# A change to a kernel

A Trainium2 kernel in raw Bass. Each change is traced through the code before it is run; then its result is given, and at the end why.

## The inputs

From the reference program:

~~~python
D_MODEL = 1024
BATCH = 1
SEQ = 2048
DEPTH = 1
CHUNK = 64
Q_BLOCK = 128
EPS = 1e-6
NEG_INF = -1e30
ATT_HEADS = 8
ATT_KV_HEADS = 2
ATT_HEAD_DIM = 64
ATT_Q_WIDTH = ATT_HEADS * ATT_HEAD_DIM
ATT_KV_WIDTH = ATT_KV_HEADS * ATT_HEAD_DIM
IDX_HEADS = 8
IDX_DIM = 32
TOPK_MAX = 256
ROPE_THETA = 500000.0
ROPE_FRACTION = 4
MLSTM_HEADS = 4
MLSTM_HEAD_DIM = 128
MLSTM_WIDTH = MLSTM_HEADS * MLSTM_HEAD_DIM
CONV_WIDTH = 4
N_GROUPS = 4
EXPERTS_PER_GROUP = 8
N_EXPERTS = N_GROUPS * EXPERTS_PER_GROUP
TOP_K_EXPERTS = 2
D_EXPERT = 512
MOE_BLOCK = 128
SPLIT_SIZES = (ATT_Q_WIDTH, ATT_KV_WIDTH, ATT_KV_WIDTH,
               IDX_HEADS * IDX_DIM, IDX_DIM, IDX_HEADS,
               MLSTM_WIDTH, MLSTM_WIDTH, MLSTM_WIDTH, MLSTM_WIDTH,
               MLSTM_HEADS, MLSTM_HEADS,
               D_MODEL, D_MODEL)
D_IN_PROJ = sum(SPLIT_SIZES)
kernel_name = 'hybrid_dsa_mlstm_hmoe_block'
~~~

The reference program's inputs, by name, type and shape:

~~~text
x: float32 [1, 2048, 1024]
positions: int32 [1, 2048]
g_norm_mix: float32 [1, 1024]
w_in: float32 [1, 1024, 5168]
g_q_att: float32 [1, 64]
g_k_att: float32 [1, 64]
w_conv_mlstm: float32 [1, 4, 1024]
b_conv_mlstm: float32 [1, 1024]
b_igate: float32 [1, 4]
b_fgate: float32 [1, 4]
g_norm_mlstm_out: float32 [1, 512]
w_proj_att: float32 [1, 512, 1024]
w_proj_mlstm: float32 [1, 512, 1024]
w_out: float32 [1, 1024, 1024]
g_norm_moe: float32 [1, 1024]
w_router_group: float32 [1, 1024, 4]
b_router_group: float32 [1, 4]
w_router_expert: float32 [1, 1024, 32]
b_router_expert: float32 [1, 32]
w_exp_gate: float32 [1, 32, 1024, 512]
w_exp_up: float32 [1, 32, 1024, 512]
w_exp_down: float32 [1, 32, 512, 1024]
~~~

## The kernel

This version passes the check below. Parts that the changes do not touch are left out, as marked.

~~~python
import math
from contextlib import ExitStack
import concourse.bass as bass
from concourse import mybir
import numpy as np
F32 = mybir.dt.float32
F32R = mybir.dt.float32r
BF16 = mybir.dt.bfloat16
I32 = mybir.dt.int32
U32 = mybir.dt.uint32
ALU = mybir.AluOpType
ACT = mybir.ActivationFunctionType
AX = mybir.AxisListType
P = 128
SEQ, DM = 2048, 1024
NT = SEQ // P
KT = DM // P
NCH = SEQ // 512
# ... lines 19 to 25 left out
MH, MD = 4, 128
NG, EG, DE = 4, 8, 512
NE = NG * EG
# ... lines 29 to 36 left out
NBLK = 63
SLOTS = NBLK * P
# ... lines 39 to 41 left out
class Steps:
    def __init__(self, eng, sem):
        self.eng, self.sem, self.done, self.at, self.k = eng, sem, 0, 0, 0
    def __call__(self, ins):
        ins.then_inc(self.sem, 1)
        self.k += 1
        self.eng.wait_ge(self.sem, self.at + (self.done + self.k))
    def body(self, at):
        self.at, self.k = at, 0
    def end(self, trips, per):
        assert self.k == per, (self.k, per)
        self.done, self.at, self.k = self.done + trips * per, 0, 0
class Prog:
# ... lines 55 to 57 left out
        self.kind = scratch_kind
    def sw_sem(self, name, primed=False):
        s = self.nc.alloc_semaphore(name)
        if primed:
            row = self.dram(name + "_row", (P, NT), I32)
            self.nc.gpsimd.dma_start(row, self.i["positions"]).then_inc(s, PRIMED)
            self.nc.gpsimd.wait_ge(s, PRIMED)
        return s
    def semaphores(self, c, prefix="", from_start=""):
        nc, held, first = self.nc, [], from_start.split()
        def release():
            nc.clear_and_free_semaphores(held)
            nc.all_engine_barrier()
        def sem(name):
            held.append(nc.alloc_semaphore(prefix + name))
            if name in first:
                nc.gpsimd.sem_inc(held[-1], START)
            return held[-1]
        c.callback(release)
        return sem
    def dram(self, name, shape, dt=F32):
        kw = {} if self.kind == "Internal" else {"kind": self.kind}
        self.d[name] = self.nc.dram_tensor(name, shape, dt, **kw).ap()
        return self.d[name]
def hold(eng, held):
    eng.sem_inc(held, 1)
# ... lines 84 to 86 left out
    nc.gpsimd.affine_select(out=tile, in_=tile, compare_op=ALU.not_equal, fill=1.0, base=0,
                            pattern=[[-1, P]], channel_multiplier=1).then_inc(sem, 1)
def rope_freqs():
# ... lines 90 to 96 stand in the diff
    ORDER = [4, 5, 6, 7, 0, 1, 2, 3]
    LASTM = NGRP * KT - 1
    with ExitStack() as c:
        sb = lambda n, s, d=F32: c.enter_context(nc.sbuf_tensor("o_" + n, s, d))
        sem = pg.semaphores(c, "o_")
        y_hi, y_lo = sb("y_hi", [P, 8, W], F32R), sb("y_lo", [P, 8, W], F32R)
        YR, REC = sb("y", [P, 4, W]), sb("inverse", [P, 4, W])
        PR = sb("p", [P, 2, 8, P])
        p_hi, p_lo = sb("p_hi", [P, 2, 8, P], F32R), sb("p_lo", [P, 2, 8, P], F32R)
        w_hi, w_lo = sb("w_hi", [P, KT, DM], F32R), sb("w_lo", [P, KT, DM], F32R)
        gt = sb("gate", [P, 2, 2, W])
        m_hi, m_lo = sb("m_hi", [P, KT, W], F32R), sb("m_lo", [P, KT, W], F32R)
        MR = sb("m", [P, 2, W])
        X, XN, XT, SQ = sb("x", [P, 2, DM]), sb("xn", [P, 2, DM]), sb("xT", [P, KT, P]), sb("sq", [P, DM], BF16)
# ... lines 111 to 120 left out
        g_in = [sem(f"gate_in{b}") for b in range(2)]
        w_in = [pg.sw_sem(f"o_w_in{k}") for k in range(2)]
        x_in = [sem(f"x_in{b}") for b in range(2)]
        st1 = [pg.sw_sem(f"x1_stored{b}") for b in range(2)]
        stn = [pg.sw_sem(f"xn_stored{b}") for b in range(2)]
        (consts, setup, sum_in, rec_ok, rec_st, rec_in, n_ok, yh, yl, ph, pl, wh, wl) = (sem(n) for n in (
# ... lines 127 to 132 left out
        def _(sp):
# ... lines 134 to 140 left out
            def gates(u):
# ... lines 142 to 144 left out
                sp.dma_start(gt[:, b, :, :], pg.d["projT"][C_GA:C_GA + 2 * DM, g * W:(g + 1) * W].rearrange("(z r) n -> r z n", z=2)[m * P:(m + 1) * P]
                             ).then_inc(g_in[b], 16)
# ... lines 147 to 162 left out
            def residual(t):
# ... lines 164 to 166 left out
                sp.dma_start(X[:, t % 2, :], i["x"][t * P:(t + 1) * P, :]).then_inc(x_in[t % 2], 16)
# ... lines 168 to 176 left out
            for g in range(NGRP):
                for m in range(KT):
# ... lines 179 to 182 left out
                    if u == 1:
                        sp.dma_start(G[:, :], i["g_norm_moe"].partition_broadcast(P)).then_inc(consts, 16)
                        sp.dma_start(WR[:, :, 0:NG], i["w_router_group"].rearrange("(k p) n -> p k n", p=P)).then_inc(consts, 16)
                        sp.dma_start(WR[:, :, NG:NR], i["w_router_expert"].rearrange("(k p) n -> p k n", p=P)).then_inc(consts, 16)
                        sp.dma_start(BI[:, 0, 0:NG], i["b_router_group"].partition_broadcast(P)).then_inc(consts, 16)
                        sp.dma_start(BI[:, 0, NG:NR], i["b_router_expert"].partition_broadcast(P)).then_inc(consts, 16)
# ... lines 189 to 285 left out
        def _(dve):
# ... lines 287 to 298 left out
            def rows(g, at):
                for x in at:
                    k = ORDER[x]
                    dve.wait_ge(yh, 8 * g + x + 1)
                    raw = REC[:, k, :] if k < 4 else YR[:, k - 4, :]
# ... lines 304 to 324 left out
            def logits(t):
                dve.wait_ge(lg_ps, t + 1)
                v.tensor_copy(LG[:, t, :], pr[:, 0:NR]).then_inc(lg_ok, 1)
            def output(t):
# ... lines 329 to 331 left out
                v.scalar_tensor_tensor(out=X[:, b, :], in0=po[:, :], scalar=0.5, in1=X[:, b, :], op0=ALU.mult, op1=ALU.add).then_inc(x1_ok, 1)
# ... lines 333 to 346 left out
            for g in range(NGRP):
                for m in range(KT):
# ... lines 349 to 353 left out
                    if g == 0:
                        dve.wait_ge(wh, m + 1)
                        v.tensor_tensor(w_lo[:, m, :], X[:, m % 2, :], w_hi[:, m, :].bitcast(F32), ALU.subtract).then_inc(wl, 1)
# ... lines 357 to 371 left out
        def _(pe):
# ... lines 373 to 419 left out
            pe.wait_ge(setup, 2)
# ... lines 421 to 427 left out
            transposes(NT - 1, 0)
            transposes(NT - 1, 1)
# ... lines 430 to 445 stand in the diff
        BE = sb("be", [1, LAST + 1], I32)
        IDN = sb("ident", [P, P])
        psX = c.enter_context(nc.psum_tensor("e_pX", [P, KT, P], F32))
# ... lines 449 to 457 stand in the diff
            nonlocal at
            size = math.prod(shape)
            at += size
            axes = " ".join("abcd"[:len(shape)])
            return room[:, at - size:at].rearrange(f"p ({axes}) -> p {axes}", **dict(zip("abcd", shape)))
        sel, OH, T2 = carve(NT, NG, EG), carve(2, NT, NE), carve(2, NT, NE)
        og, ge, pr4 = (carve(NT, NG) for _ in range(3))
        il, il2, o1, o2, pr8 = (carve(NT, EG) for _ in range(5))
# ... lines 466 to 476 stand in the diff
        hot = XG[:, 0, :].bitcast(BF16)[:, 0:2 * NT * NBLK].rearrange("p (s b) -> p s b", b=NBLK)
        w_in = [sem(f"w{u}") for u in range(NU)]
# ... lines 479 to 488 stand in the diff
                             "hh_ok", "hl_ok", "y_ps", "ya_ok", "yv_ok"))
        ix_ok = sem("ix_ok")
        x_in, y_st = pg.sw_sem("e_x_in"), pg.sw_sem("e_y_st", primed=True)
        block = c.enter_context(nc.Block())
        wg, wu, wd = i["w_exp_gate"], i["w_exp_up"], i["w_exp_down"]
        def blocks_in_use(eng):
            eng.wait_ge(be_ok, 1)
            return (eng.value_load(BE[0:1, USED:USED + 1], min_val=2 * NT, max_val=NBLK),
                    eng.value_load(BE[0:1, LAST:LAST + 1], min_val=2 * NT - 1, max_val=NBLK - 1))
        @block.sync
        def _(sp):
            def load_gate_up(e, cond, last=None):
                for u in range(KT):
                    if last is not None:
                        sp.wait_ge(gl, last * KT + (u + 1))
                        hold(sp, held)
                    sp.dma_start(raw[:, u, 0:DE], wg[bass.ds(e, 1), u * P:(u + 1) * P, :].rearrange("o p n -> (o p) n"), **cond).then_inc(w_in[u], 16)
                    sp.dma_start(raw[:, u, DE:2 * DE], wu[bass.ds(e, 1), u * P:(u + 1) * P, :].rearrange("o p n -> (o p) n"), **cond).then_inc(w_in[u], 16)
            def load_down(e, cond, last=None):
                for k in range(KH):
                    if last is not None:
                        sp.wait_ge(dl, last * KH + (k + 1))
                        hold(sp, held)
                    sp.dma_start(raw[:, KT + k, :], wd[bass.ds(e, 1), k * P:(k + 1) * P, :].rearrange("o p n -> (o p) n"), **cond).then_inc(w_in[KT + k], 16)
# ... lines 513 to 534 stand in the diff
            for k in range(KH):
                sp.wait_ge(w_in[KT + k], 16 * used)
                hold(sp, held)
        @block.gpsimd
        def _(pool):
            g = nc.gpsimd
            g.iota(w4i[:, 0, :], [[-1, NG]], base=NG, channel_multiplier=0)
# ... lines 542 to 544 left out
            g.iota(ci[:, :], [[1, P]], base=0, channel_multiplier=0).then_inc(r_set, 1)
# ... lines 546 to 551 left out
            identity(nc, pool, IDN[:, :], setup)
            pool.wait_ge(hot_ok, 1)
            g.tensor_tensor(in_blk[:, :, 1, :], hot, tf[:, :, :].broadcast_to([P, 2 * NT, NBLK]), ALU.mult).then_inc(blk_ok, 1)
            used, end = blocks_in_use(pool)
            def gather(n, b):
                pool.indirect_dma_start(XG[:, b, :], None, pg.d["xn"], bass.IndirectOffsetOnAxis(ix[:, b:b + 1].bitcast(U32), 0)).then_inc(x_in, 16)
            def indices(n, b):
# ... lines 559 to 605 stand in the diff
            pe.wait_ge(cnt_in, 1)
            nc.tensor.matmul(psY[:, 0:512], lt[:, :], OB[:, :, :].rearrange("p t e -> p (t e)"), start=True, stop=True)
            nc.tensor.matmul(psY[:, 512:1024], ones[:, :], OB[:, :, :].rearrange("p t e -> p (t e)"), start=True, stop=True).then_inc(cnt_ps, 1)
            pe.wait_ge(setup, 2)
            pe.wait_ge(ef_in, 1)
            nc.tensor.matmul(psH[0:1, 0, :], ef[:, :], IDN[:, :], start=True, stop=True).then_inc(ef_ps, 1)
            pe.wait_ge(blk_ok, 2)
# ... lines 613 to 618 left out
            used, end = blocks_in_use(pe)
# ... lines 620 to 625 left out
            def gate_up(n):
                pe.wait_ge(xl_ok, n + 1)
                pe.wait_ge(h_ok, n)
                for k in range(KT):
                    pe.wait_ge(gl, n * KT + (k + 1))
# ... lines 631 to 635 left out
            def hidden_t(n):
                pe.wait_ge(h_ok, n + 1)
# ... lines 638 to 640 left out
            def down(n):
# ... lines 642 to 644 left out
                for k in range(KH):
                    pe.wait_ge(dl, n * KH + (k + 1))
# ... lines 647 to 654 left out
            def next_block(n, b):
                hidden_t(n - 1)
                gate_up(n)
                rows_t(n + 1, b)
                down(n - 1)
            with pe.Fori(0, NBLK // 2) as t:
                n = 2 * t + 1
                with pe.If(n < used):
                    next_block(n, 0)
                    with pe.If(n + 1 < used):
                        next_block(n + 1, 1)
            hidden_t(end)
            down(end)
        @block.scalar
        def _(act):
# ... lines 670 to 672 left out
            nc.scalar.activation(xp[:, :, :], df[:, :, :], ACT.Exp).then_inc(ex_ok, 1)
            for u in range(EARLY):
# ... lines 675 to 681 stand in the diff
                act.wait_ge(gu_ps, n * KT)
                nc.scalar.copy(x_hi[:, :, :], psX[:, :, :]).then_inc(xh_ok, 1)
            def gate_up_weights(n, lo, hi, first=False):
                for u in range(lo, hi):
                    act.wait_ge(w_in[u], 32 * n + 32)
                    if not first:
                        act.wait_ge(gu_ps, (n - 1) * KT + (u + 1))
                    nc.scalar.copy(w_hi[:, u, :], raw[:, u, :]).then_inc(gh, 1)
            def gate(n):
                act.wait_ge(gu_ps, n * KT + KT)
                act.wait_ge(h_ok, n)
                nc.scalar.activation(SG[:, :], psG[:, 0, :], ACT.Silu).then_inc(sg_ok, 1)
            def down_operands(n):
# ... lines 695 to 697 left out
                for k in range(KH):
                    act.wait_ge(w_in[KT + k], 16 * n + 16)
                    nc.scalar.copy(w_hi[:, KT + k, :], raw[:, KT + k, :]).then_inc(dh, 1)
            def result(n):
                act.wait_ge(y_ps, n + 1 + START)
                act.wait_ge(y_st, 16 * n + PRIMED)
                nc.scalar.copy(Y[:, 0:512], psY[:, 0:512]).then_inc(ya_ok, 1)
# ... lines 705 to 711 left out
            def next_block(n):
                down_operands(n - 1)
                gate_up_weights(n + 1, 0, EARLY)
                gate(n)
                rows(n + 1)
                gate_up_weights(n + 1, EARLY, KT)
                result(n - 1)
            with act.Fori(0, NBLK // 2) as t:
                n = 2 * t + 1
                with act.If(n < used):
                    next_block(n)
                    with act.If(n + 1 < used):
# ... lines 724 to 734 stand in the diff
            v = nc.vector
            dve.wait_ge(r_set, 1)
            v.tensor_copy(w4[:, :, :], w4i[:, :, :])
# ... lines 738 to 744 stand in the diff
                n = x.shape[2]
                s(v.tensor_reduce(m[:, :, 0], x, AX.X, ALU.max))
                s(v.tensor_tensor(pri, x, m.broadcast_to([P, NT, n]), ALU.is_equal))
                s(v.tensor_tensor(pri, pri, w.broadcast_to([P, NT, n]), ALU.mult))
                s(v.tensor_reduce(mt[:, :, 0], pri, AX.X, ALU.max))
                s(v.tensor_tensor(hot, pri, mt[:, :, :].broadcast_to([P, NT, n]), ALU.is_equal))
            first_max(groups, gm[:, :, :], og, pr4, w4[:, :, :])
            v.tensor_tensor(ge, groups, gm[:, :, :].broadcast_to([P, NT, NG]), ALU.subtract).then_inc(ex_in, 1)
            s(v.tensor_tensor(sel, LG[:, :, NG:NR].rearrange("p t (g e) -> p t g e", e=EG),
# ... lines 754 to 783 left out
            v.tensor_scalar(le[:, :], be[:, :], pf[:, :], 0.0, ALU.is_le, ALU.add, accum_out=ef[:, :]).then_inc(ef_in, 1)
# ... lines 785 to 792 left out
            v.tensor_tensor(hot, BLf[:, :, :].broadcast_to([P, 2 * NT, NBLK]), cf[:, :, 0:NBLK].broadcast_to([P, 2 * NT, NBLK]), ALU.is_equal).then_inc(hot_ok, 1)
            s(v.scalar_tensor_tensor(out=ROWf[:, :, :], in0=BLf[:, :, :], scalar=-float(P), in1=SLf[:, :, :], op0=ALU.mult, op1=ALU.add))
            for k in range(2):
                part = slice(k * NT, (k + 1) * NT)
                v.tensor_tensor(in_row[:, part, :], ROWf[:, part, :].broadcast_to([P, NT, P]), cf[:, :, :].broadcast_to([P, NT, P]), ALU.is_equal
                                ).then_inc(row_ok, 1)
            dve.wait_ge(ef_ps, 1)
            v.tensor_scalar(BE[:, 0:NBLK], psH[0:1, 0, 0:NBLK], float(NE - 1), None, ALU.min)
# ... lines 801 to 811 stand in the diff
            used, end = blocks_in_use(dve)
            def rows(n):
                dve.wait_ge(xh_ok, n + 1)
                nc.vector.tensor_tensor(x_lo[:, :, :], psX[:, :, :], x_hi[:, :, :].bitcast(F32), ALU.subtract).then_inc(xl_ok, 1)
            def gate_up_weights(n, lo, hi):
# ... lines 817 to 826 stand in the diff
                for k in range(KH):
                    dve.wait_ge(dh, n * KH + (k + 1))
                    nc.vector.tensor_tensor(w_lo[:, KT + k, :], raw[:, KT + k, :], w_hi[:, KT + k, :].bitcast(F32), ALU.subtract).then_inc(dl, 1)
            def result(n):
                dve.wait_ge(y_ps, n + 1 + START)
                dve.wait_ge(y_st, 16 * n + PRIMED)
                nc.vector.tensor_copy(Y[:, 512:], psY[:, 512:]).then_inc(yv_ok, 1)
# ... lines 834 to 866 stand in the diff
    out["b_igate"] = np.repeat(out["b_igate"], NT).reshape(MH * NT, 1)
    out["b_fgate"] = np.repeat(out["b_fgate"], NT).reshape(MH * NT, 1)
    out["w_conv_mlstm"] = np.ascontiguousarray(out["w_conv_mlstm"].reshape(CONV, 2 * MH, P).transpose(2, 0, 1))
    out["b_conv_mlstm"] = np.ascontiguousarray(out["b_conv_mlstm"].reshape(2 * MH, P).T)
# ... lines 871 to 891 left out
        sem = pg.semaphores(c)
        w_v = i["w_in"].rearrange("(k p) n -> p k n", p=P)
        head_operands(pg, c, sem, h_hi, h_lo, w_v, w_raw, w_hi, w_lo)
def head_operands(pg, c, sem, h_hi, h_lo, w_v, w_raw, w_hi, w_lo):
    nc, i = pg.nc, pg.i
    sb = lambda n, s, d=F32: c.enter_context(nc.sbuf_tensor("a_" + n, s, d))
    TAB, CE = sb("tables", [P, 4, SEQ]), sb("expanded", [P, 2, 4, P])
    X, T1, T2, SQ = sb("x", [P, 3, 512]), sb("t1", [P, 2, 512]), sb("t2", [P, 512]), sb("sq", [P, 3, 512])
# ... lines 900 to 908 left out
    (loads, setup, sin_arg, sin_ok, ce_ok, wh_ok, wl_ok, unit_ok, x_ok, ev_ok, t1_ok, rot_ok, t2_ok, aux_ps, aux_ok, y_ok, hi_ok, lo_ok, own_v, own_p) = (
        sem("a_" + n) for n in ("loads", "setup", "sin_arg", "sin_ok", "expanded_ok", "w_hi_ok", "w_lo_ok", "unit_ok", "x_ok", "unit_out_ok", "t1_ok",
# ... lines 911 to 917 left out
    XT = 8
# ... lines 919 to 922 left out
    w_in, consts, ident_ok, eps_ok, table_ok = (sem(n) for n in ("w_in", "p1_consts", "p1_ident", "p1_eps", "p1_table"))
# ... lines 924 to 936 left out
    def _(sp):
        def load(m):
            tile = ORDER[m] if m < HEAD else m
            sp.wait_ge(wl_ok, m)
            sp.dma_start(w_raw[:, :, :], w_v[:, :, tile * P:(tile + 1) * P]).then_inc(w_in, 16)
        def store(u):
            tile, q = ORDER[u // NCH], u % NCH
            if u >= ROPED:
                sp.wait_ge(aux_ok, u + 9)
                sp.dma_start(pg.d["v"][:, 4 * q:4 * q + 4, :, :], T1[:, u % 2, :].rearrange("p (t v d) -> p t v d", v=AKV, d=AD)).then_inc(v_st[u % 2], 16)
                return
            sp.wait_ge(hi_ok, u + 1)
            sp.wait_ge(lo_ok, u + 1)
            for s, part in enumerate((HI, LO)):
                if u < IDX:
                    out = pg.d["iq_parts"][s, (tile - 6) * P:(tile - 5) * P, cols(q)]
                elif u < KEY:
                    out = pg.d["ik_parts"][s, :, cols(q)]
                elif tile == 4:
                    out = pg.d["k_parts"][s, :, cols(q)]
                else:
                    out = pg.d["q_parts"][s, tile * P:(tile + 1) * P, cols(q)]
                rows = ID if IDX <= u < KEY else P
                sp.dma_start(out, part[0:rows, u % 2, :].bitcast(F32)).then_inc(hl_st[u % 2], 16)
# ... lines 961 to 969 left out
        sp.dma_start(w_raw[:, :, :], w_v[:, :, ORDER[0] * P:(ORDER[0] + 1) * P]).then_inc(w_in, 16)
        for t in range(4, XT):
            tokens(t)
        sp.dma_start(pos_i[:, :], i["positions"]).then_inc(loads, 16)
        for b in range(2):
            sp.dma_start(gains[b * AD:(b + 1) * AD, 0:1], i["g_q_att"].rearrange("(d o) -> d o", o=1)).then_inc(loads, 16)
            sp.dma_start(gains[b * AD:(b + 1) * AD, 1:2], i["g_k_att"].rearrange("(d o) -> d o", o=1)).then_inc(loads, 16)
# ... lines 977 to 1178 left out
    def _(dve):
# ... lines 1180 to 1184 left out
        def expand(a):
# ... lines 1186 to 1191 left out
            to = CE[:, a % 2, :, :].rearrange("p t (h d) -> p t h d", d=d)
# ... lines 1193 to 1226 left out
        def turned(t):
            for h, ks in halves(t):
                dve.wait_ge(hi_done, h + 1)
                at = slice(t * P, (t + 1) * P)
                v.tensor_tensor(h_lo[:, ks, at], aux[:, h % 2, :].rearrange("p (k n) -> p k n", n=P), h_hi[:, ks, at].bitcast(F32), ALU.subtract).then_inc(lo_done, 1)
# ... lines 1232 to 1243 left out
        dve.wait_ge(loads, 16 * 5)
# ... lines 1245 to 1251 left out
        A, K, KH, KL = ang[:, :, :], kk[:, :, :], kh[:, :, :], kl[:, :, :]
# ... lines 1253 to 1308 left out
        return min(UNITS * KT, AT_ONCE + int(self.us / self.per))
def tail_and_index(pg, h_hi, h_lo, w_raw, w_hi, w_lo):
# ... lines 1311 to 1317 stand in the diff
        out_t = sb("out", [P, 2, 512])
# ... lines 1319 to 1330 stand in the diff
        mask_st = [pg.sw_sem(f"x_mask_stored{j}") for j in range(4)]
        z_ok, relu_ok, sum_ok, sg_ok, flip_ok, cand_ok, act_cnt, t_ok, back_ok, m_ok, mb_ok, own_s = (sem(n) for n in (
# ... lines 1333 to 1335 left out
        CUM = [S[:, j, 0:SEQ // 2].bitcast(mybir.dt.float16) for j in range(4)]
        SEL = [S[:, j, SEQ // 2:SEQ].bitcast(BF16) for j in range(4)]
        MB = [S[:, j, 0:SEQ // 2].bitcast(BF16) for j in range(4)]
        w_v = i["w_in"].rearrange("(k p) n -> p k n", p=P)
# ... lines 1340 to 1344 left out
        def _(sp):
            def load(m):
                at, w = cols(m)
                if m > READY:
                    sp.wait_ge(wl_ok, m - READY)
                sp.dma_start(w_raw[:, :, 0:w], w_v[:, :, at:at + w]).then_inc(w_in, 16)
            def store(u):
                at, w = cols(u // NCH)
                sp.wait_ge(ev_ok, u + 1)
                sp.dma_start(proj[at:at + w, (u % NCH) * 512:(u % NCH + 1) * 512], out_t[0:w, u % 2, :]).then_inc(stored[u % 2], 16)
            for k in range(4):
                sp.dma_start(IK[k * ID:(k + 1) * ID, :].bitcast(F32), pg.d["ik_parts"][k % 2]).then_inc(loads, 16)
            sp.dma_start(IW[:, :, :], pg.d["iw"]).then_inc(loads, 16)
            for m in range(TAIL):
                store(NCH * m)
                store(NCH * m + 1)
# ... lines 1361 to 1375 stand in the diff
                if x >= 2:
                    pool.wait_ge(z_ok, sum(IH * len(pieces(n)) for n in BLOCKS[:x - 1]))
# ... lines 1378 to 1381 left out
            def store(x, j):
                n = BLOCKS[x]
                pool.wait_ge(mb_ok, x + 1)
                pool.dma_start(mask_d[n][:, 0:width(n)], MB[j][:, 0:width(n)]).then_inc(mask_st[j], 16)
            load(0)
            load(1)
            nc.gpsimd.memset(neg[:, :], NEG)
            nc.gpsimd.memset(onei[:, :], 1)
            for z in (cnt, need, thr):
                nc.gpsimd.memset(z[:, :], 1.0 if z is thr else 0.0)
# ... lines 1392 to 1398 stand in the diff
                    if x + k + 2 < len(BLOCKS):
                        load(x + k + 2)
                for j, _ in quad:
                    store(x, j)
# ... lines 1403 to 1406 left out
        def _(pe):
# ... lines 1408 to 1441 left out
            pe.wait_ge(loads, 80)
# ... lines 1443 to 1464 left out
        def _(act):
            pace, state = Pace(), [0, 0]
            def weights(m):
                w = cols(m)[1]
                act.wait_ge(w_in, 16 * (m - READY) + 16)
                act.wait_ge(unit_ok, NCH * (m - 1))
                nc.scalar.copy(w_hi[:, m % 2, :, 0:w], w_raw[:, :, 0:w]).then_inc(wh_ok, 1)
            def out(u):
                w = cols(u // NCH)[1]
                act.wait_ge(unit_ok, u + 1)
                if u >= 2:
                    act.wait_ge(stored[u % 2], 16 * (u // 2))
# ... lines 1477 to 1492 left out
            act.wait_ge(setup, 1)
            k = x = f = b = e = 0
            for g, quad in enumerate(QUADS):
# ... lines 1496 to 1506 left out
                for j, n in mine:
                    nc.scalar.activation(S[:, j, 0:width(n)], S[:, j, 0:width(n)], ACT.Identity, scale=sg[:, j:j + 1]).then_inc(flip_ok, 1)
# ... lines 1509 to 1640 left out
def attend_and_recur(pg):
# ... lines 1642 to 1646 left out
    RW = MH * NT
# ... lines 1648 to 1655 left out
    at_nm, at_st, at = {0: 0}, {}, 1
# ... lines 1657 to 1680 left out
    with ExitStack() as c:
        sb = lambda n, s, d=F32: c.enter_context(nc.sbuf_tensor("t_" + n, s, d))
        sem = pg.semaphores(c, "t_")
# ... lines 1684 to 1687 left out
        X, MN, WI = sb("m_X", [P, 2, 4, MH, P]), sb("m_MN", [P, 2, MH, P]), sb("m_WI", [P, 2, MH, P])
# ... lines 1689 to 1703 left out
        gF, gI, ge, gl, gb, gd, gc, gM = (sb("g_" + n, [RW, P]) for n in ("F", "I", "e", "l", "b", "d", "cm", "M"))
# ... lines 1705 to 1713 left out
        SQ = T2
# ... lines 1715 to 1720 left out
        setup, idf_ok, idb_ok, row_ok = (sem(n) for n in ("setup", "idf_ok", "idb_ok", "row_ok"))
# ... lines 1722 to 1725 left out
        y_st = [sem(f"y_stored{b}") for b in range(2)]
# ... lines 1727 to 1730 left out
        g_in, c_in, taps = pg.sw_sem("t_g_in"), pg.sw_sem("t_u_in"), sem("u_taps_ok")
        u_in = [sem(f"u_in{b}") for b in range(3)]
        c_st = [sem(f"u_stored{b}") for b in range(3)]
        pad, y0_ok, tap_ok, th_ok, cy_ok = (sem("u_" + n) for n in ("pad", "y0_ok", "tap_ok", "th_ok", "out_ok"))
        x_in = [sem(f"m_x_in{b}") for b in range(2)]
        r_in = [sem(f"m_rows_in{b}") for b in range(2)]
        ym_st = [sem(f"m_stored{b}") for b in range(2)]
        (m_in, m_set, qw_ok, ar_ok, e_ok, s_ps, mp_ok, kw_ok, v_ps, vo_ok, n_ps, n1_ok, sq_ok, cs_ok, u_ps, cn_ok, t1_ok, h_ok, yt_ps, ym_ok) = (
            sem("m_" + n) for n in ("in", "set", "qw_ok", "ar_ok", "e_ok", "s_ps", "pt_ok", "kw_ok", "v_ps", "v_ok", "n_ps", "n1_ok", "sq_ok",
                                    "scaled_ok", "u_ps", "cn_ok", "t1_ok", "h_ok", "y_ps", "ym_ok"))
# ... lines 1741 to 1748 left out
        def _(sp):
# ... lines 1750 to 1767 left out
            def load_chunk(k):
                b, at = k % 2, slice(k * P, (k + 1) * P)
# ... lines 1770 to 1773 left out
            def load_convolved(k):
                b, at = k % 2, slice(k * P, (k + 1) * P)
# ... lines 1776 to 1859 left out
            def store(s):
                n, v = STEPS[s]
                sp.wait_ge(ou_ok, s + 1)
                for k in range(2):
                    sp.dma_start(y_d[k * AD:(k + 1) * AD, 2 * v:2 * v + 2, n * P:(n + 1) * P],
                                 OU[0:AD, s % 2, k::2, :]).then_inc(y_st[s % 2], 16)
                sp.dma_start(sum_d[v * R4:(v + 1) * R4, n * P:(n + 1) * P].rearrange("(o h) n -> o h n", o=1), OU[AD:AD + 1, s % 2, :, :]
                             ).then_inc(y_st[s % 2], 16)
# ... lines 1868 to 2222 left out
        def _(dve):
# ... lines 2224 to 2248 left out
            def side(f):
# ... lines 2250 to 2319 left out
                if k is not None:
# ... lines 2321 to 2323 left out
                    v_.scalar_tensor_tensor(out=KW[:, :, :], in0=B2[:, 1, :].rearrange("p (h n) -> p h n", n=P), scalar=KS_SCALE,
                                            in1=COL[:, 3, :, k:k + 1].broadcast_to([P, MH, P]), op0=ALU.mult, op1=ALU.mult).then_inc(kw_ok, 1)
                k = chunk_at(f, 8)
                if k is not None:
# ... lines 2328 to 2331 left out
                    v_.tensor_reduce(ss[:, :], SQ[:, :, :], AX.X, ALU.add).then_inc(ss_ok, 1)
                k = chunk_at(f, 10)
                if k is not None:
                    dve.wait_ge(sc_ok, k + 1)
                    if k:
                        dve.wait_ge(h_ok, k)
                    v_.tensor_tensor(T1[:, :, :], N1[:, :, 0:MD], sc[:, :].unsqueeze(2).broadcast_to([P, MH, MD]), ALU.mult).then_inc(t1_ok, 1)
# ... lines 2339 to 2366 left out
def build(nc, ins, out):
    pg = Prog(nc, ins)
    pg.out = out
# ... lines 2370 to 2378 left out
    with ExitStack() as c:
        LG, BI = c.enter_context(nc.sbuf_tensor("logits", [P, NT, NG + NE], F32)), c.enter_context(nc.sbuf_tensor("router_bias", [P, 1, NG + NE], F32))
# ... lines 2381 to 2383 left out
def kernel(**inputs):
    import concourse.bacc as bacc
    from concourse.bass_utils import run_bass_kernel_spmd
    nc = bacc.Bacc("TRN2", target_bir_lowering=False, num_devices=1, dynamic_dma_scratch_size=8192)
    arrays, ins = {}, {}
# ... lines 2389 to 2395 stand in the diff
~~~

## The check

Each version is built for the chip and then run in the instruction-level simulator with its race detector on. The run must end, and the outputs must be finite and agree with the reference within bounds. A version can fail by a data race, a semaphore race, a deadlock, NaN or inf, wrong values, a read of memory that it has not written, or a refusal by the build. The simulator fills memory that was never written with NaN and refuses most reads of bytes that still belong to an earlier tile.

## Change 1, to the kernel above

~~~diff
--- before.py
+++ after.py
@@ -90,7 +90,7 @@
     return [float(np.float32(np.float64(ROPE_THETA) ** (-2.0 * j / 16))) for j in range(8)]
 def merge_and_output(pg, LG, BI):
     nc, i = pg.nc, pg.i
-    x1_d, xn_d = pg.dram("x1", (SEQ, DM)), pg.dram("xn", (SEQ, DM))
+    x1_d, xn_d = pg.out, pg.dram("xn", (SEQ, DM))
     rec_d = pg.d["inverse_sums"]
     NR, W, NGRP = NG + NE, 512, SEQ // 512
     TILES = W // P
@@ -430,16 +430,19 @@
             router(NT - 1)
 def route_and_experts(pg, LG, BI):
     nc, i = pg.nc, pg.i
-    yb_d = pg.d["slot_out"]
-    NR, KH, XBUF, YBUF = NG + NE, DE // P, 8, 6
+    gate_d = pg.dram("gates_of_tokens", (SEQ, 4))
+    NR, KH, ROOM = NG + NE, DE // P, 6
     NU = KT + KH
     with ExitStack() as c:
         sb = lambda n, s, d=F32: c.enter_context(nc.sbuf_tensor("e_" + n, s, d))
         sem = pg.semaphores(c, "e_", "y_ps ya_ok yv_ok")
         raw = sb("raw", [P, NU, 1024])
         w_hi, w_lo = sb("w_hi", [P, NU, 1024], F32R), sb("w_lo", [P, NU, 1024], F32R)
-        XG, Y, work = sb("xg", [P, 2, DM]), sb("y", [P, DM]), sb("work", [P, XBUF, DM])
+        XG, Y, work = sb("xg", [P, 2, DM]), sb("y", [P, DM]), sb("work", [P, ROOM, DM])
         IX, IXF, ix = sb("ix", [P, NBLK + 2], I32), sb("ix_f", [P, NBLK]), sb("ix_now", [P, 2], I32)
+        TO, TOF, to, pad = sb("to", [P, NBLK], I32), sb("to_f", [P, NBLK]), sb("to_now", [P, 3], I32), sb("pad", [P, 1])
+        T4, GR = sb("gate_table", [P, NT, 4]), sb("gate_rows", [P, 2, 4])
+        HIT, GT, SLOT = sb("hit", [P, 2, 2]), sb("gate_now", [P, 2, 1]), sb("slot_now", [P, 2, 1])
         x_hi, x_lo = sb("x_hi", [P, KT, P], F32R), sb("x_lo", [P, KT, P], F32R)
         SG, H = sb("sg", [P, DE]), sb("h", [P, DE])
         h_hi, h_lo = sb("h_hi", [P, KH, P], F32R), sb("h_lo", [P, KH, P], F32R)
@@ -449,9 +452,7 @@
         psG = c.enter_context(nc.psum_tensor("e_pG", [P, 2, DE], F32))
         psH = c.enter_context(nc.psum_tensor("e_pH", [P, KH, P], F32))
         psY = c.enter_context(nc.psum_tensor("e_pY", [P, DM], F32))
-        SL, GA = sb("slots", [P, 2, NT], I32), sb("gates", [P, 2, NT])
-        X = [work[:, t, :] for t in range(XBUF)] + [raw[:, u, :] for u in range(KT)]
-        YG = [raw[:, KT + k, :] for k in range(KH)] + [XG[:, b, :] for b in range(2)]
+        GA = sb("gates", [P, 2, NT])
         room = work[:, :, :].rearrange("p a b -> p (a b)")
         at = 0
         def carve(*shape):
@@ -466,11 +467,12 @@
         rank, tot, cum = carve(NT, NE), carve(NT, NE), carve(NT + 1, NE)
         OB, lt, ones = (carve(n // 2).bitcast(BF16) for n in (NT * NE, P, P))
         OB = OB.rearrange("p (t e) -> p t e", e=NE)
-        assert at <= XBUF * DM
+        assert at <= ROOM * DM
         gm, gs, m1, m2, mt, df, xp, dn = (sb(n, [P, NT, 1]) for n in ("gm", "gs", "m1", "m2", "mt", "df", "exp_df", "dn"))
         nb, be, bs, le, ef = sb("nb", [P, NE]), sb("blocks_end", [P, NE]), sb("bs", [P, 1, NE]), sb("le", [P, NE]), sb("ef", [P, 1])
         SLf, BLf, ROWf = (sb(n, [P, 2 * NT, 1]) for n in ("slf", "blf", "rowf"))
         w4i, w8i, ti, pi, ci = sb("w4i", [P, 1, NG], I32), sb("w8i", [P, 1, EG], I32), sb("ti", [P, 2, NT], I32), sb("pi", [P, 1], I32), sb("ci", [P, P], I32)
+        pf1 = sb("pf1", [P, 1])
         w4, w8, tf, pf, cf = sb("w4", [P, 1, NG]), sb("w8", [P, 1, EG]), sb("tf", [P, 2 * NT, 1]), sb("pf", [P, 1]), sb("cf", [P, 1, P])
         in_row = raw[:, KT:KT + 2, :].rearrange("p a b -> p (a b)").bitcast(BF16).rearrange("p (s r) -> p s r", r=P)
         in_blk = raw[:, KT + 2:KT + 4, :].rearrange("p a b -> p (a b)").bitcast(BF16)[:, 0:2 * NT * 2 * NBLK].rearrange("p (s z b) -> p s z b", z=2, b=NBLK)
@@ -479,10 +481,8 @@
         held = sem("held")
         (r_set, own, ex_in, ex_ok, cnt_in, cnt_ps, ef_in, ef_ps, be_ok, hot_ok, blk_ok, row_ok, tab_ps, tab_ok) = (sem("r_" + n) for n in (
             "set", "own", "ex_in", "ex_ok", "cnt_in", "cnt_ps", "ef_in", "ef_ps", "be_ok", "hot_ok", "blk_ok", "row_ok", "tab_ps", "tab_ok"))
-        g_in = [pg.sw_sem(f"rows_gathered{b}") for b in range(YBUF)]
-        r_in = [sem(f"residual_in{t}") for t in range(NT)]
-        o_st = [sem(f"stored{b}") for b in range(2)]
-        c_first, c_ok = sem("first_added"), sem("both_added")
+        t4_ok, t4_st, to_set, to_ok, hit_ok, gate_ok, slot_ok = (sem(n) for n in ("table_ok", "table_stored", "to_set", "to_ok", "hit_ok", "gate_ok", "slot_ok"))
+        gr_in = pg.sw_sem("e_gate_rows_in")
         EARLY = KT - 2
         (setup, gh, gl, dh, dl, xt_ps, xh_ok, xl_ok, gu_ps, sg_ok, h_ok, ht_ps, hh_ok, hl_ok, y_ps, ya_ok, yv_ok) = (
             sem(n) for n in ("setup", "gate_up_hi", "gate_up_lo", "down_hi", "down_lo", "xt_ps", "xh_ok", "xl_ok", "gu_ps", "sg_ok", "h_ok", "ht_ps",
@@ -513,22 +513,18 @@
             def expert(n):
                 return sp.value_load(BE[0:1, bass.ds(n, 1)], min_val=0, max_val=NE - 1)
             load_gate_up(0, {})
+            sp.wait_ge(t4_ok, 1)
+            sp.dma_start(gate_d.rearrange("(t p) c -> p t c", p=P), T4[:, :, :]).then_inc(t4_st, 16)
             used, end = blocks_in_use(sp)
             e1 = expert(1)
             sp.wait_ge(tab_ok, 1)
             load_down(0, {})
             load_gate_up(e1, dict(cond=e1 != 0), 0)
-            for t in range(XBUF):
-                sp.dma_start(X[t], pg.d["x1"][t * P:(t + 1) * P, :]).then_inc(r_in[t], 16)
             with sp.Fori(1, NBLK) as n:
                 with sp.If(n < used):
                     before, this, after = expert(n - 1), expert(n), expert(n + 1)
                     load_gate_up(after, dict(cond=after != this), n)
                     load_down(this, dict(cond=this != before), n - 1)
-            sp.wait_ge(gl, KT * used + KT)
-            hold(sp, held)
-            for t in range(XBUF, NT):
-                sp.dma_start(X[t], pg.d["x1"][t * P:(t + 1) * P, :]).then_inc(r_in[t], 16)
             for u in range(KT):
                 sp.wait_ge(w_in[u], 32 * used + 32)
                 hold(sp, held)
@@ -559,47 +555,77 @@
                 nc.gpsimd.tensor_copy(ix[:, b:b + 1], IX[:, bass.ds(n, 1)]).then_inc(ix_ok, 1)
                 pool.wait_ge(ix_ok, n + 1)
                 hold(pool, held)
-            def store(n):
+            def gate_rows(b):
+                pool.indirect_dma_start(GR[:, b, :], None, gate_d, bass.IndirectOffsetOnAxis(ix[:, b:b + 1].bitcast(U32), 0)).then_inc(gr_in, 16)
+            def gate(n, b):
+                g.tensor_scalar(HIT[:, b, :], GR[:, b, 0:2], SLOT[:, b, :], None, ALU.is_equal).then_inc(hit_ok, 1)
+                pool.wait_ge(hit_ok, 2 * n + 1)
+                hold(pool, held)
+                g.tensor_tensor(HIT[:, b, :], HIT[:, b, :], GR[:, b, 2:4], ALU.mult).then_inc(hit_ok, 1)
+                g.tensor_scalar(SLOT[:, b, :], SLOT[:, b, :], float(2 * P), None, ALU.add).then_inc(slot_ok, 1)
+                pool.wait_ge(hit_ok, 2 * n + 2)
+                hold(pool, held)
+                g.tensor_tensor(GT[:, b, :], HIT[:, b, 0:1], HIT[:, b, 1:2], ALU.add).then_inc(gate_ok, 1)
+                pool.wait_ge(slot_ok, n + 1)
+                hold(pool, held)
+            def targets(n, b):
+                g.tensor_copy(to[:, b:b + 1], TO[:, bass.ds(n, 1)]).then_inc(to_ok, 1)
+            def add_rows(n, b):
+                pool.wait_ge(to_ok, n + 1)
+                hold(pool, held)
                 pool.wait_ge(ya_ok, n + 1 + START)
                 pool.wait_ge(yv_ok, n + 1 + START)
-                pool.dma_start(yb_d[bass.ds(n * P, P), :], Y[:, :]).then_inc(y_st, 16)
+                hold(pool, held)
+                pool.indirect_dma_start(pg.out, bass.IndirectOffsetOnAxis(to[:, b:b + 1].bitcast(U32), 0), Y[:, :], None, compute_op=ALU.add).then_inc(y_st, 16)
             pool.wait_ge(tab_ok, 1)
             indices(0, 0)
             gather(0, 0)
             indices(1, 1)
+            pool.wait_ge(t4_st, 16)
+            gate_rows(0)
             pool.wait_ge(x_in, 16)
             gather(1, 1)
+            pool.wait_ge(gr_in, 16)
+            gate_rows(1)
+            pool.wait_ge(to_set, 1)
+            targets(0, 0)
+            gate(0, 0)
             pool.wait_ge(x_in, 32)
             pool.wait_ge(xt_ps, 1)
             indices(2, 0)
             gather(2, 0)
+            pool.wait_ge(gr_in, 32)
+            gate_rows(0)
             def next_rows(n, b):
                 pool.wait_ge(x_in, 16 * n + 32)
+                pool.wait_ge(gr_in, 16 * n + 32)
                 pool.wait_ge(xt_ps, n + 1)
+                hold(pool, held)
+                gate(n, 1 - b)
                 indices(n + 2, 1 - b)
                 gather(n + 2, 1 - b)
-                store(n - 1)
+                gate_rows(1 - b)
+                add_rows(n - 1, b)
+                targets(n, 1 - b)
             with pool.Fori(0, NBLK // 2) as t:
                 n = 2 * t + 1
                 with pool.If(n < used):
                     next_rows(n, 0)
                     with pool.If(n + 1 < used):
                         next_rows(n + 1, 1)
-            store(end)
+            g.tensor_copy(to[:, 2:3], TO[:, bass.ds(end, 1)]).then_inc(to_ok, 1)
+            pool.wait_ge(to_ok, used + 1)
+            hold(pool, held)
+            add_rows(end, 2)
             pool.wait_ge(x_in, 16 * used + 32)
+            pool.wait_ge(gr_in, 16 * used + 32)
+            hold(pool, held)
             pool.wait_ge(y_st, 16 * used + PRIMED)
             hold(pool, held)
             pool.wait_ge(dl, KH * used)
             hold(pool, held)
             pool.wait_ge(xt_ps, used + 1)
             hold(pool, held)
-            for t in range(NT):
-                for k in range(2):
-                    q = 2 * t + k
-                    if q >= YBUF:
-                        pool.wait_ge(c_ok if k else c_first, t - YBUF // 2 + 1)
-                    pool.indirect_dma_start(YG[q % YBUF], None, yb_d, bass.IndirectOffsetOnAxis(SL[:, k, t:t + 1].bitcast(U32), 0)
-                                            ).then_inc(g_in[q % YBUF], 16)
         @block.tensor
         def _(pe):
             pe.wait_ge(r_set, 3)
@@ -675,7 +701,7 @@
                 act.wait_ge(w_in[u], 32)
                 nc.scalar.copy(w_hi[:, u, :], raw[:, u, :]).then_inc(gh, 1)
             act.wait_ge(hot_ok, 1)
-            nc.scalar.activation(in_blk[:, :, 0, :], hot, ACT.Identity, scale=pf[:, :]).then_inc(blk_ok, 1)
+            nc.scalar.activation(in_blk[:, :, 0, :], hot, ACT.Identity, scale=pf1[:, :]).then_inc(blk_ok, 1)
             used, end = blocks_in_use(act)
             def rows(n):
                 act.wait_ge(xt_ps, n + 1)
@@ -724,11 +750,6 @@
                         next_block(n + 1)
             down_operands(end)
             result(end)
-            for t in range(NT):
-                act.wait_ge(c_ok, t + 1)
-                act.dma_start(pg.out[t * P:(t + 1) * P, :], X[t]).then_inc(o_st[t % 2], 16)
-            for b in range(2):
-                act.wait_ge(o_st[b], 16 * (NT // 2))
         @block.vector
         def _(dve):
             s = Steps(dve, own)
@@ -738,7 +759,11 @@
             v.tensor_copy(w8[:, :, :], w8i[:, :, :])
             v.tensor_copy(tf[:, :, 0], ti[:, :, :].rearrange("p k t -> p (k t)"))
             v.tensor_copy(pf[:, :], pi[:, :])
-            v.tensor_copy(cf[:, 0, :], ci[:, :])
+            s(v.tensor_copy(cf[:, 0, :], ci[:, :]))
+            v.tensor_scalar(pf1[:, :], pf[:, :], 1.0, None, ALU.add)
+            v.tensor_scalar(pad[:, :], pf[:, :], float(SEQ + 1), None, ALU.add)
+            v.tensor_copy(SLOT[:, 0, :], pf[:, :])
+            v.tensor_scalar(SLOT[:, 1, :], pf[:, :], float(P), None, ALU.add)
             s(v.tensor_tensor(LG[:, :, :], LG[:, :, :], BI[:, :, :].broadcast_to([P, NT, NR]), ALU.add))
             groups = LG[:, :, 0:NG]
             def first_max(x, m, hot, pri, w):
@@ -801,11 +826,14 @@
             v.memset(BE[:, NBLK:USED], NE - 1)
             v.tensor_copy(BE[:, USED:USED + 1], be[0:1, NE - 1:NE])
             v.tensor_scalar(BE[:, LAST:LAST + 1], be[0:1, NE - 1:NE], -1.0, None, ALU.add).then_inc(be_ok, 1)
-            v.tensor_copy(SL[:, :, :].rearrange("p k t -> p (k t)"), SLf[:, :, 0])
+            v.tensor_copy(T4[:, :, 0:2], SLf[:, :, 0].rearrange("p (k t) -> p t k", k=2))
+            v.tensor_copy(T4[:, :, 2:4], GA[:, :, :].rearrange("p k t -> p t k")).then_inc(t4_ok, 1)
             dve.wait_ge(tab_ps, 1)
             s(v.tensor_copy(IXF[:, :], psG[:, 0, 0:NBLK]))
             s(v.scalar_tensor_tensor(out=IXF[:, :], in0=psG[:, 0, NBLK:2 * NBLK], scalar=float(P), in1=IXF[:, :], op0=ALU.mult, op1=ALU.add))
-            v.tensor_copy(IX[:, 0:NBLK], IXF[:, :]).then_inc(tab_ok, 1)
+            v.tensor_scalar(IX[:, 0:NBLK], IXF[:, :], -1.0, 0.0, ALU.add, ALU.max).then_inc(tab_ok, 1)
+            s(v.tensor_scalar(TOF[:, :], IXF[:, :], 0.0, pad[:, :], ALU.is_equal, ALU.mult))
+            v.scalar_tensor_tensor(out=TO[:, :], in0=TOF[:, :], scalar=-1.0, in1=IXF[:, :], op0=ALU.add, op1=ALU.add).then_inc(to_set, 1)
             for u in range(EARLY):
                 dve.wait_ge(gh, u + 1)
                 v.tensor_tensor(w_lo[:, u, :], raw[:, u, :], w_hi[:, u, :].bitcast(F32), ALU.subtract).then_inc(gl, 1)
@@ -817,10 +845,11 @@
                 for u in range(lo, hi):
                     dve.wait_ge(gh, n * KT + (u + 1))
                     nc.vector.tensor_tensor(w_lo[:, u, :], raw[:, u, :], w_hi[:, u, :].bitcast(F32), ALU.subtract).then_inc(gl, 1)
-            def hidden(n):
+            def hidden(n, b):
                 dve.wait_ge(sg_ok, n + 1)
                 dve.wait_ge(ht_ps, n)
-                nc.vector.tensor_tensor(H[:, :], psG[:, 1, :], SG[:, :], ALU.mult).then_inc(h_ok, 1)
+                dve.wait_ge(gate_ok, n + 1)
+                nc.vector.scalar_tensor_tensor(out=H[:, :], in0=psG[:, 1, :], scalar=GT[:, b, :], in1=SG[:, :], op0=ALU.mult, op1=ALU.mult).then_inc(h_ok, 1)
             def down_operands(n):
                 dve.wait_ge(hh_ok, n + 1)
                 nc.vector.tensor_tensor(h_lo[:, :, :], psH[:, :, :], h_hi[:, :, :].bitcast(F32), ALU.subtract).then_inc(hl_ok, 1)
@@ -834,33 +863,24 @@
             rows(0)
             gate_up_weights(0, EARLY, KT)
             gate_up_weights(1, 0, EARLY)
-            hidden(0)
+            hidden(0, 0)
             rows(1)
             gate_up_weights(1, EARLY, KT)
-            def next_block(n):
+            def next_block(n, b):
                 down_operands(n - 1)
                 gate_up_weights(n + 1, 0, EARLY)
-                hidden(n)
+                hidden(n, b)
                 rows(n + 1)
                 gate_up_weights(n + 1, EARLY, KT)
                 result(n - 1)
             with dve.Fori(0, NBLK // 2) as t:
                 n = 2 * t + 1
                 with dve.If(n < used):
-                    next_block(n)
+                    next_block(n, 1)
                     with dve.If(n + 1 < used):
-                        next_block(n + 1)
+                        next_block(n + 1, 0)
             down_operands(end)
             result(end)
-            for t in range(NT):
-                dve.wait_ge(r_in[t], 16)
-                for k in range(2):
-                    q = 2 * t + k
-                    if k:
-                        dve.wait_ge(c_first, t + 1)
-                    dve.wait_ge(g_in[q % YBUF], 16 * (q // YBUF + 1))
-                    nc.vector.scalar_tensor_tensor(out=X[t], in0=YG[q % YBUF], scalar=GA[:, k, t:t + 1], in1=X[t],
-                                                   op0=ALU.mult, op1=ALU.add).then_inc(c_ok if k else c_first, 1)
 def layout(a):
     out = {n: np.ascontiguousarray(v[0]) for n, v in a.items()}
     out["positions"] = np.ascontiguousarray(out["positions"].reshape(NT, P).T)
@@ -1311,7 +1331,6 @@
     nc, i = pg.nc, pg.i
     proj = pg.d["projT"]
     mask_d = pg.dram("mask", (NT, P, SEQ), BF16)
-    yb_d = pg.dram("slot_out", (SLOTS, DM))
     with ExitStack() as c:
         sb = lambda n, s, d=F32: c.enter_context(nc.sbuf_tensor("x_" + n, s, d))
         sem = pg.semaphores(c, "x_")
@@ -1319,12 +1338,12 @@
         IK, IQ, IW = sb("ik", [P, SEQ], F32R), sb("iq", [P, 2, IH, P], F32R), sb("iw", [P, NT, IH])
         S, R, G = sb("score", [P, 4, SEQ]), sb("relu", [P, 2, 1024]), sb("above", [P, SEQ], BF16)
         BIT, BITF, onei = sb("bits", [P, 33], I32), sb("bits_f", [P, 32]), sb("one_i", [P, 4], I32)
-        neg, Z = sb("neg", [P, 1]), sb("zeros", [P, 1, DM // 4])
+        neg = sb("neg", [P, 1])
         cnt, pos, sg, need, thr, miss, t, ties = (sb(n, [P, 4]) for n in ("count", "is_pos", "sign", "need", "count_thr", "miss", "kth", "ties"))
         cand, drop, nxt = (sb(n, [P, 4], I32) for n in ("cand", "drop", "next_up"))
         ps = c.enter_context(nc.psum_tensor("x_ps", [P, 4, 512], F32))
         zp = c.enter_context(nc.psum_tensor("x_z", [P, 2, 1024], F32))
-        w_in, loads, setup, z_set, z_st = (sem(n) for n in ("w_in", "loads", "setup", "zeros_set", "zeros_stored"))
+        w_in, loads, setup = (sem(n) for n in ("w_in", "loads", "setup"))
         wh_ok, wl_ok, unit_ok, ev_ok = (sem(n) for n in ("w_hi_ok", "w_lo_ok", "unit_ok", "unit_out_ok"))
         iq_in = [sem(f"iq_in{b}") for b in range(2)]
         stored = [sem(f"unit_stored{b}") for b in range(2)]
@@ -1361,15 +1380,9 @@
                 if m + 2 < TAIL:
                     load(m + 2)
                 store(NCH * m + 2)
-                if m == 0:
-                    sp.wait_ge(z_set, 1)
-                for n in range(2 * NT + 2 * m, min(2 * NT + 2 * m + 2, NBLK)):
-                    sp.dma_start(yb_d[n * P:(n + 1) * P, :].rearrange("p (r n) -> p r n", r=4), Z[:, :, :].broadcast_to([P, 4, DM // 4])
-                                 ).then_inc(z_st, 16)
                 store(NCH * m + 3)
             for b in range(2):
                 sp.wait_ge(stored[b], 16 * (UNITS // 2))
-            sp.wait_ge(z_st, 16 * (NBLK - 2 * NT))
         @block.gpsimd
         def _(pool):
             def load(x):
@@ -1392,7 +1405,6 @@
             for n in range(31):
                 nc.gpsimd.memset(BIT[:, n:n + 1], 1 << (30 - n))
             nc.gpsimd.memset(BIT[:, 31:33], 0).then_inc(setup, 1)
-            nc.gpsimd.memset(Z[:, :, :], 0.0).then_inc(z_set, 1)
             x = 0
             for g, quad in enumerate(QUADS):
                 for k in range(len(quad)):
@@ -2389,7 +2401,7 @@
     for name, a in layout({n: np.asarray(v) for n, v in inputs.items()}).items():
         arrays["in_" + name] = a
         ins[name] = nc.dram_tensor("in_" + name, a.shape, mybir.dt.from_np(a.dtype), kind="ExternalInput").ap()
-    out = nc.dram_tensor("out_0_dram", (SEQ, DM), F32, kind="ExternalOutput").ap()
+    out = nc.dram_tensor("out_0_dram", (SEQ + P, DM), F32, kind="ExternalOutput").ap()
     build(nc, ins, out)
     r = run_bass_kernel_spmd(nc, [arrays], core_ids=[0])
-    return r.results[0]["out_0_dram"].reshape(1, SEQ, DM)
+    return r.results[0]["out_0_dram"][:SEQ].reshape(1, SEQ, DM)
~~~

### Trace

1. The diff, in order.
- `x1_d` becomes `pg.out`.
- The expert stage loses `slot_out`, `SL`, `X` and `YG`, and gains `gate_d`, `TO`, `TOF`, `to`, `pad`, `T4`, `GR`, `HIT`, `GT`, `SLOT` and `pf1`. `work` shrinks from 8 to 6 rows.
- Semaphores `g_in, r_in, o_st, c_first, c_ok` go. `t4_ok, t4_st, to_set, to_ok, hit_ok, gate_ok, slot_ok, gr_in` come.
- SP stores `T4` and drops the residual loads and the `gl` wait.
- Pool gathers gate rows, computes gates and scatter-adds `Y` into `pg.out`. The final gathers go.
- ACT scales by `pf1` and loses the output stores.
- DVE builds one-based token numbers, targets and the table, gates `H`, and loses the combine.
- The index stage loses its zero fills `Z`, `z_set` and `z_st`.
- The output has `SEQ + P` rows and is sliced on return.

2. Does the carve still fit `ROOM * DM` = 6144? `sel` 512, `OH` and `T2` 1024 each: 2560. Three of 64: 2752. Five of 128: 3392. `rank` and `tot` 512 each, `cum` 17*32 = 544: 4960. `OB` 256, `lt` 64, `ones` 64: 5344. The assert holds. SBUF use falls by 8 KiB in `work` and rises by about 1 KiB.

3. Are the token numbers right? `pf1` is p+1, at most 128, exact in bf16. A filled row gives IXF = p+1+128t, and an empty row 0. `IX` = max(IXF-1, 0), so an empty row gathers token 0. `pad` = p+2049. For an empty row TOF = 2049+p and TO = 2048+p; for a filled row TO = IXF-1. Thus empties go to rows 2048..2175, inside `SEQ + P`. Targets within one scatter are distinct: a token occurs once per expert, and pad rows differ by partition. That meets the Trainium skill's DMA page, which demands unique indices in one indirect accumulate.

4. Are the new DVE reads ordered? `s(v.tensor_copy(cf...))` waits, and the in-order queue puts `pf` before it; `pf1`, `pad` and `SLOT` follow. The next `s(...)` covers them. `IXF` is under `s` before `IX` and `TOF`, and `TOF` is under `s` before `TO`. `hot_ok` is raised long after `pf1`, so the ACT read is ordered. `SLf` feeds the `ROWf` step before `T4`. The line that writes `GA` is left out, so its place is not judged.

5. Gate selection. `SLOT` starts at p and p+128 and gains 256 per use, so block n sees 128n+p. Gate rows hold two slots and two gates. At most one slot equals, so `GT` is that gate or 0. For an empty row of token 0 no slot equals its own number, so `GT` = 0 and H = 0. Scaling H before the down product equals scaling Y, by linearity.

6. Pool counts. `gate(n)` raises `hit_ok` to 2n+1, waits, raises it to 2n+2, waits. `slot_ok` reaches n+1. At n=0 that is 1, 2 and 1; at n=5, 11, 12 and 6. The waits lie between dependent Pool instructions, and the operands all start at partition 0. Buffer choice: at n=1, b=0, gate uses 1, targets writes column 1, and `add_rows(0, 0)` uses column 0. `hidden(1, 1)` agrees. At n=2 all swap.

7. Can `GR` or `ix` be overwritten early? Before n=1, three gate gathers were issued; the wait 16*1+32 = 48 covers them. `indices(3, 1)` follows that wait. `gate_rows(1)` follows the gate, whose `hit_ok` wait shows `GR` was read. In the preamble, `gr_in >= 16` precedes `gate_rows(1)` and precedes `indices(2, 0)`. In total 3 + (used-1) gathers give 16*used+32, the final wait.

8. Can `gate(n)` overwrite `GT` while `hidden(n-2)` reads it? Pool first waits `xt_ps >= n+1`. The PE reaches `rows_t(n)` in `next_block(n-1)`, after `hidden_t(n-2)`, which waits `h_ok >= n-1`. So that read is done. The same chain passes the older `GT` add before `HIT` is reused.

9. Can `to` be overwritten while a scatter uses it? `targets(n, 1-b)` reuses the column of scatter n-2. It follows `add_rows(n-1)`, which waits `ya_ok >= n + START`; ACT raised that after `y_st >= 16*(n-1) + PRIMED`, meaning scatters 0..n-2 landed. The same wait orders successive scatters on `pg.out`, which the Trainium skill's DMA page requires for accumulates on the same bytes. For the tail, `to_ok` reaches used from `targets` and used+1 from the copy to column 2; both waits match. Column 2 is fresh.

10. Is there a cycle? `hidden(n)` needs `gate(n)`, which needs `rows_t(n)` and gather n+1, plus the previous trip's `add_rows(n-2)`. That needs `down(n-2)` and `result(n-2)`, both in the compute engines' trip n-1, which needs `hidden(n-1)`. `gate(n-1)` precedes `add_rows(n-2)` on Pool. For the start, `gate(0)` needs `to_set`, the table store and a gather; DVE raises `t4_ok` and `to_set` before any `hidden`. SP's `t4_ok` wait comes after `load_gate_up(0, {})`, which needs nothing. No cycle.

11. Removed waits. `gl` and `gh` for block `used` have no final waiter now. DVE and ACT issue them before `result(end)`; Pool waits `yv_ok` and `ya_ok` for that result. The queues are strict FIFO by the Trainium skill's PSUM page, so the clear follows. `t4_st` is waited at 16. Final scatters are waited by `y_st >= 16*used + PRIMED`, used scatters plus the prime.

12. Legality. The accumulating indirect DMA is on Pool, the queue the Trainium skill's DMA page names for it. `HIT`, `GR` and `SLOT` are SBUF on Pool. In `hidden`, only `psG` is a PSUM input.

13. Initial contents of `pg.out`. Rows below 2048 hold x1 from the merge stage; its `st1` waits are left out, but the stage ends in `all_engine_barrier`. Rows 2048..2175 have no printed writer, and the accumulate reads them: 0 is added to whatever they hold. If that is NaN, it stays in rows cut off by `[:SEQ]`. Whether the simulator refuses an accumulate onto an unwritten output row, the printed lines do not show. The removed zero fill served the gather of `slot_out`, which is gone. This stays open as a risk.

14. Weighing: the counts, buffers and ordering close. The riskiest new access is the scatter-add into `pg.out`, closed against itself by `act.wait_ge(y_st, 16 * n + PRIMED)`, with the pad rows sliced away on return. The forecast is a pass; the remaining danger is the read of unwritten pad rows.

Verdict before the run: it passes the check (chance of passing: 69 in 100).

### Result

The version passed the check. It also gave the right result on a Trainium2 chip.

## Why change 1 passed

A near version failed with a semaphore race:

~~~text
SemaphoreRace: Pool (I-25268) waits for semaphore $144 e_gate_rows_in >= 16, which can be met by Pool (I-25257) (incremented it to 16) and also by Pool (I-25264) (incremented it to 32): on hardware the wait may pass after either.
~~~

From that version to this one:

~~~diff
--- before.py
+++ after.py
@@ -559,6 +559,4 @@
                 pool.indirect_dma_start(GR[:, b, :], None, gate_d, bass.IndirectOffsetOnAxis(ix[:, b:b + 1].bitcast(U32), 0)).then_inc(gr_in, 16)
             def gate(n, b):
-                pool.wait_ge(gr_in, 16 * n + 16)
-                hold(pool, held)
                 g.tensor_scalar(HIT[:, b, :], GR[:, b, 0:2], SLOT[:, b, :], None, ALU.is_equal).then_inc(hit_ok, 1)
                 pool.wait_ge(hit_ok, 2 * n + 1)
@@ -578,4 +576,5 @@
                 pool.wait_ge(ya_ok, n + 1 + START)
                 pool.wait_ge(yv_ok, n + 1 + START)
+                hold(pool, held)
                 pool.indirect_dma_start(pg.out, bass.IndirectOffsetOnAxis(to[:, b:b + 1].bitcast(U32), 0), Y[:, :], None, compute_op=ALU.add).then_inc(y_st, 16)
             pool.wait_ge(tab_ok, 1)
@@ -587,4 +586,5 @@
             pool.wait_ge(x_in, 16)
             gather(1, 1)
+            pool.wait_ge(gr_in, 16)
             gate_rows(1)
             pool.wait_ge(to_set, 1)
@@ -595,8 +595,11 @@
             indices(2, 0)
             gather(2, 0)
+            pool.wait_ge(gr_in, 32)
             gate_rows(0)
             def next_rows(n, b):
                 pool.wait_ge(x_in, 16 * n + 32)
+                pool.wait_ge(gr_in, 16 * n + 32)
                 pool.wait_ge(xt_ps, n + 1)
+                hold(pool, held)
                 gate(n, 1 - b)
                 indices(n + 2, 1 - b)
~~~

The place most easily broken is the count on `gr_in`, which every gate-row gather raises by 16. A wait on it is sound only if each later gather's increment is ordered after that wait or after the increments that the wait counts.

The passing code keeps this. `pool.wait_ge(gr_in, 16)` stands before `gate_rows(1)`, `pool.wait_ge(gr_in, 32)` before the third gather, and `pool.wait_ge(gr_in, 16 * n + 32)` stands second in `next_rows`, after the `x_in` wait. At n = 1 that is 48, the total of the three gathers issued, so at each wait only the newest gather can be outstanding.

The near version waited inside `gate(n)` with `16 * n + 16`. At n = 0 that is 16, after `gate_rows(0)` and `gate_rows(1)` had both been issued. The message says so: the wait for `e_gate_rows_in >= 16` can be met by the Pool instruction that "incremented it to 16" or the one that "incremented it to 32". Likely these are those two gathers.

The rule comes from the message. The Trainium skill's DMA page gives the chip's reason: two DMAs in flight on one semaphore let early engine completions of the later one fill the count, so the wait may pass before the first has landed. A chip run of the near version: not run.

The trace in hindsight. Step 7 decided it: it lists `gr_in >= 16` before `gate_rows(1)` and 48 before n = 1, which is the placement the near version lacked, though it asks about overwriting rather than about which gather can meet a wait.

Step 10 holds where it puts `down(n-2)` and `result(n-2)` in the compute engines' trip n-1, as `next_block(n-1)` calls both with n-2.

Step 11 is false about `gh`: DVE's `gate_up_weights(n + 1, EARLY, KT)` at n = used-1 still waits for `gh` up to `KT * used + KT`, so only `gl` lost its final waiter. Its conclusion stands, because DVE issues the last `gl` increments before `result(end)`, whose `yv_ok` Pool waits for.

Steps 4 and 13 rested on left-out lines: the writer of `GA` and the `st1` waits. The pass settles step 13's doubt for the simulator, which did not refuse the accumulate onto the unwritten pad rows; the chip run gave the right result.

To carry over. When a change adds DMAs that share one semaphore, check at each wait that each further increment is ordered after that wait or after those the wait counts, so that no later DMA in flight can help meet it.
